# Transformer block: adaptive norm, indexed sparse attention, convolution, squared-ReLU feed-forward

A Trainium2 kernel in raw Bass, and a series of changes to it. Each change is traced through the code, then its result is given.

The kernel runs one block over 512 prompt tokens and 8 sample rows, with hand-placed SBUF regions and the eight PSUM banks held in `ps`, of shape `[P, 8, 512]`. The sync engine streams weight tiles into `raw`; the scalar engine copies them to `w_hi`, Pool computes the remainder `w_lo`, and the tensor engine adds three products per weight slice into one of two bank pairs given by `pair(T)`. The vector and scalar engines empty these pairs and do the norms, rotations, softmax, convolution taps and residuals, while Pool gathers cached key and value rows. Each engine has its own instruction stream, with first passes peeled from the hardware loops, and all order between engines comes from counting semaphores such as `split_used`, `lo_done`, `pvs_out` and `u_staged`. Regions of SBUF and banks of PSUM are reused from phase to phase, so a wait also protects the readers of the earlier contents.

## The inputs

The reference program's inputs, by name, type and shape:

~~~text
x_prompt: float32 [1, 512, 2048]
x_sample: float32 [8, 1, 2048]
cache_k: float32 [1, 80, 128, 8, 128]
cache_v: float32 [1, 80, 128, 8, 128]
cache_kidx: float32 [1, 80, 128, 64]
state_conv: float32 [1, 8, 30, 1024]
page_table: int32 [8, 8]
c_prompt: float32 [1, 2048]
c_sample: float32 [8, 2048]
norm1_g: float32 [1, 2048]
w_ada: float32 [1, 2048, 12288]
b_ada: float32 [1, 12288]
w_in: float32 [1, 2048, 6224]
conv_w: float32 [1, 31, 1024]
conv_b: float32 [1, 1024]
conv_ln_g: float32 [1, 1024]
conv_ln_b: float32 [1, 1024]
w_out: float32 [1, 2048, 2048]
norm2_g: float32 [1, 2048]
w_ff1: float32 [1, 2048, 8192]
w_ff2: float32 [1, 8192, 2048]
final_g: float32 [2048]
~~~

## The kernel

This version passes the check below. Parts that the changes do not touch are left out, as marked.

~~~python
import concourse.bass as bass
from concourse import mybir
F32 = mybir.dt.float32
F32R = mybir.dt.float32r
U32 = mybir.dt.uint32
I32 = mybir.dt.int32
ACT = mybir.ActivationFunctionType
ALU = mybir.AluOpType
AX = mybir.AxisListType.X
ds = bass.ds
P = 128
D = 2048
KT = D // P
NP = 512
NS = 8
N = NP + NS
NH = N // 2
QT = NP // P
C = 1024
CT = C // P
H = 8
HI = 16
DI = 64
W = 31
PAST = 1024
PAGE = 128
PAGES = PAST // PAGE
NK = PAST + 1
TOPP = 128
TOPS = 256
FF = 8192
FB = 8
BLOCKS = FF // (FB * P)
EPS = 1e-6
TAKEN = -3.0e38
FUTURE = -1.0e38
TAKEN_BELOW = -2.0e38
MASKED = -1.0e30
SCALE = 128.0 ** -0.5
UPT = 4
KU = 4
RAW = 4
SPLIT = 8
T_QI, T_MISC, T_Q, T_K, T_V, T_CONV, T_OUT, T_FF = 0, 8, 9, 17, 25, 33, 49, 65
U_FF = T_FF * UPT
U_BLOCK = FB * UPT + KT * 2
T_BLOCK = FB + KT
U_ALL = U_FF + BLOCKS * U_BLOCK
MISC_COL = 6224 - P
MISC_SKIP = P - DI - HI
def build(nc, a, o):
    def at(name, shape, dt, offset):
        return nc.alloc_sbuf_tensor_at(name, shape, dt, offset=offset)
    def size(shape):
        n = 4
        for s in shape[1:]:
            n *= s
        return (n + 31) // 32 * 32
    def region(start):
        here = [start]
        def put(name, shape, dt=F32):
            t = at(name, shape, dt, here[0])
            here[0] += size(shape)
            assert here[0] <= 229344, (name, here[0])
            return t
        put.here = here
        return put
# ... lines 68 to 81 left out
    X = keep.here[0]
# ... lines 83 to 91 left out
    XT = X + 3 * 16640
# ... lines 93 to 95 left out
    rstd = stat("rstd", [P, N])
    sq = stat("sq", [P, 2, N])
    cwrow = at("cwrow", [W, C], F32, stat.here[0])
    t1 = stat("t1", [P, 2, N])
    hs = stat("hs", [P, KT, NS])
    csil = at("csil", [9, D], F32, XT)
    m0 = region(X)
    q = m0("q", [P, H, N])
    k = m0("k", [P, H, N])
    conv = m0("conv", [P, CT, N])
    qi = at("qi", [P, HI // 2, N], F32, X + 2 * 16640)
    sc = m0("sc", [P, 1280])
    wtok = m0("wtok", [P, QT, HI])
# ... lines 109 to 137 left out
    ptab = e0("ptab", [NS, PAGES], I32)
    ptf = e0("ptf", [NS, PAGES])
    prow = e0("prow", [1, NS * PAGES], I32)
    i8 = e0("i8", [NS, 2, 8], U32)
    wis8 = e0("wis8", [NS, HI])
    nw = e0("nw", [NS, HI * NS])
    l0 = region(m0.here[0])
    kg = l0("kg", [P, 2, C])
    vg = l0("vg", [P, 2, C])
    vh = l0("vh", [P, QT, P])
    pr = l0("pr", [P, 1280])
    qh = l0("qh", [P, N])
    qsb = l0("qsb", [P, H])
    u = l0("u", [P, W - 1 + NP])
# ... lines 152 to 162 left out
    ridx = l0("ridx", [P, 2], U32)
    pm = l0("pm", [P, 16])
    ssm = l0("ssm", [H, 4])
    yb = l0("yb", [P, NS])
    yb2 = l0("yb2", [P, NS])
    dg = l0("dg", [H, H])
    b_hi = at("b_hi", [P, FB, N], F32R, X)
    b_lo = at("b_lo", [P, FB, N], F32R, X + 16640)
    tl = region(act_at)
    grow = tl("grow", [P, D])
    yrow = tl("yrow", [P, 2, D])
    fsq = tl("fsq", [P, D])
    fstat = tl("fstat", [P, 5, 8])
    ps = nc.alloc_psum_tensor("ps", [P, 8, 512], F32)
    xspill = nc.dram_tensor("xspill", [P, KT * N], F32).ap()
    def sem(name):
        return nc.alloc_semaphore(name)
# ... lines 180 to 222 left out
    def loop(eng, n, body, first=1, last=0):
        for i in range(min(first, n)):
            body(i)
        if n - first - last == 1:
            body(first)
        elif n - first - last > 1:
            with eng.Fori(first, n - last) as i:
                body(i)
        for i in range(max(n - last, first), n):
            body(i)
    def pick(t, i):
        return t[:, ds(i, 1), :].rearrange("p a n -> p (a n)")
    def pick2(t, i):
        return t[:, ds(i, 1), :].rearrange("p a (h n) -> p (a h) n", h=2)
    def two(t):
        return t.rearrange("p (h n) -> p h n", h=2)
    def pair(T):
        return ps[:, 2 * (T % 2):2 * (T % 2) + 2, 0:NH]
    def freed(T):
        if T < T_V:
            return free_dve, T + 1
        if T < T_OUT:
            return free_act, T - T_V + 1
        return free_dve, T_V + T - T_OUT + 1
# ... lines 247 to 259 left out
    with nc.Block() as block:
        @block.sync
        def _(sp):
            sp.dma_start(crow[0:1, :], a["c_prompt"]).then_inc(c_in, 16)
            sp.dma_start(crow[1:9, :], a["c_sample"]).then_inc(c_in, 16)
            sp.dma_start(ident[:], a["const_ident"]).then_inc(ident_in, 16)
            at_row = 0
            for name, n in (("norm1_g", KT), ("norm2_g", KT), ("conv_b", CT), ("conv_ln_g", CT), ("conv_ln_b", CT)):
# ... lines 268 to 287 left out
            def load(G, src):
                for uu in range(4):
                    if not isinstance(G, int) or G >= 1:
                        sp.wait_ge(lo_done, 4 * (G - 1) + uu + 1)
                    sp.dma_start(raw[:, uu, :].rearrange("p (k m) -> p k m", k=KU), src(uu)).then_inc(raw_landed[uu], 16)
            def in_tile(T, col):
                load(T, lambda uu: w_in[:, uu, :, ds(col, P)])
# ... lines 295 to 298 left out
            for i, name in enumerate(("const_cos", "const_sin", "const_icos", "const_isin")):
                sp.dma_start(rope[:, i, :], a[name]).then_inc(const_in, 16)
            sp.dma_start(caus[:], a["const_future"]).then_inc(const_in, 16)
            sp.dma_start(onehot[:], a["const_onehot"]).then_inc(const_in, 16)
# ... lines 303 to 309 left out
            def q_tiles(b):
                if not isinstance(b, int):
                    sp.wait_ge(kid_tr, b)
                for page in range(PAGES):
                    r = sp.value_load(prow[0:1, ds(b * PAGES + page, 1)], min_val=0, max_val=a["cache_kidx"].shape[1] - 1)
                    sp.dma_start(kraw[:, page, :], kidx_pages[ds(r, 1)].rearrange("a s d -> s (a d)")).then_inc(kraw_in, 16)
                in_tile(T_Q + 3 + b, 2048 + (3 + b) * P)
            loop(sp, NS, q_tiles)
            loop(sp, 13, lambda i: in_tile(T_Q + 11 + i, 2048 + (11 + i) * P), first=0)
            def conv_tiles(j):
                in_tile(T_CONV + 2 * j, j * P)
                in_tile(T_CONV + 2 * j + 1, C + j * P)
            conv_tiles(0)
            def conv_loop(j):
                if isinstance(j, int) and j == 0:
                    sp.wait_ge(kv_stored[0], 32 * 8)
                    sp.wait_ge(kv_stored[1], 32 * 8)
                else:
                    sp.wait_ge(pv_mm, j)
                if isinstance(j, int) and j == 0:
                    sp.wait_ge(idx_tr, 1)
                sp.dma_start(vh[:], kv_out[1][:, :, ds(j, 1), :].rearrange("p t a d -> p t (a d)")).then_inc(vh_in, 16)
                if not isinstance(j, int) or j > 0:
                    sp.wait_ge(p_tr, j)
                sp.dma_start(st[:], state[:, :, ds(j * P, P)]).then_inc(st_in, 16)
                if isinstance(j, int) and j == CT - 1:
                    for i in range(2):
                        load(T_OUT + i, lambda uu, i=i: w_out[:, uu, :, i * P:(i + 1) * P])
# ... lines 338 to 349 left out
        def _(pool):
            def split_lo(G, gp):
                for uu in range(4):
                    pool.wait_ge(hi_done, 4 * G + uu + 1)
                    nc.gpsimd.tensor_tensor(w_lo[:, 4 * gp + uu, :, :].rearrange("p k m -> p (k m)"), raw[:, uu, :],
                                            w_hi[:, 4 * gp + uu, :, :].rearrange("p k m -> p (k m)").bitcast(F32),
                                            ALU.subtract).then_inc(lo_done, 1)
            def split_pair(G, gp):
                split_lo(G, gp)
                split_lo(G + 1, 1 - gp)
            nc.gpsimd.memset(ones[:], 1.0).then_inc(ones_set, 1)
            loop(pool, 17, lambda i: split_pair(2 * i, 0), first=0)
            split_lo(34, 0)
            def gathers(j):
                pool.wait_ge(rows_ready, 1)
                if not isinstance(j, int) or j > 0:
                    pool.wait_ge(km_done, j)
                    pool.wait_ge(vg_in, 32 * j)
                nc.gpsimd.tensor_copy(ridx[:], rows[:, :, ds(j, 1)].rearrange("p t a -> p (t a)")).then_inc(ridx_set, 1)
                pool.drain()
                for t in range(2):
                    nc.gpsimd.indirect_dma_start(kg[:, t, :], None, cache_k,
                                                 bass.IndirectOffsetOnAxis(ap=ridx[:, t:t + 1], axis=0)).then_inc(kg_in, 16)
                split_lo(T_CONV + 2 + 2 * j + 1, 0)
                pool.wait_ge(rows_ready, 1)
                if isinstance(j, int) and j == 0:
                    pool.wait_ge(kv_tr, 16)
                else:
                    pool.wait_ge(pvs_mm, j)
                for t in range(2):
                    nc.gpsimd.indirect_dma_start(vg[:, t, :], None, cache_v,
                                                 bass.IndirectOffsetOnAxis(ap=ridx[:, t:t + 1], axis=0)).then_inc(vg_in, 16)
            def conv_loop(j):
                split_lo(T_CONV + 2 + 2 * j, 1)
                gathers(j)
# ... lines 385 to 387 left out
        def _(act):
            def copy(out, in_):
                return nc.scalar.activation(out, in_, ACT.Copy)
            def split_hi(G, gp, which=range(4)):
                for uu in which:
                    act.wait_ge(raw_landed[uu], 16 * (G + 1))
                    if not isinstance(G, int) or G >= 2:
                        act.wait_ge(split_used, 4 * G + uu - 7)
                    copy(w_hi[:, 4 * gp + uu, :, :].rearrange("p k m -> p (k m)"), raw[:, uu, :]).then_inc(hi_done, 1)
            act.wait_ge(c_in, 32)
            nc.scalar.activation(csil[:], crow[:], ACT.Sigmoid).then_inc(silu_sig, 1)
# ... lines 399 to 403 left out
            def squares(x_of, n0, count, ready):
                for f in range(count):
                    ready(f)
                    if n0 + f >= 2:
                        act.wait_ge(sq_summed, n0 + f - 1)
                    nc.scalar.activation(sq[:, f % 2, :], x_of(f), ACT.Square).then_inc(sq_done, 1)
            def std(n):
                act.wait_ge(var_done, n)
                nc.scalar.activation(rstd[:], rstd[:], ACT.Sqrt).then_inc(std_done, 1)
            def hs_split(n):
                act.wait_ge(hs_done, n)
                copy(a_hi[:, :, NP:N], hs[:]).then_inc(hs_hi, 1)
            def norm_hi(n, shift):
                for f in range(KT):
                    act.wait_ge(t1_done, KT * n + f + 1)
                    nc.scalar.activation(a_hi[:, f, 0:NP], t1[:, f % 2, 0:NP], ACT.Identity,
                                         bias=mod[:, shift + f, 0:1]).then_inc(nhi_done, 1)
# ... lines 421 to 423 left out
            def ada_rows(i):
                for e in range(2):
                    act.wait_ge(ada_used, 4 * (2 * i + e + 1))
                    if not isinstance(i, int):
                        act.wait_ge(ada_tr, 2 * i + e - 1)
                    copy(arow[:, e, :], ps[0:9, e, :]).then_inc(ada_row, 1)
            loop(act, 12, ada_rows)
            act.wait_ge(rstd_done, 1)
# ... lines 432 to 437 left out
            def swap(T, tp, step):
                act.wait_ge(split_used, 4 * (T + 1))
                if not isinstance(T, int) or T >= 2:
                    act.wait_ge(free_dve, T - 1)
# ... lines 442 to 445 left out
            def qi_body(i):
                for e in range(2):
                    if isinstance(i, int) and i == 0:
                        act.wait_ge(spilled, 16)
                        act.wait_ge(nlo_done, KT + 1)
                    swap(2 * i + e, e, 32)
                    split_hi(2 * i + e + 2, e)
            loop(act, 4, qi_body)
            act.wait_ge(split_used, 4 * (T_MISC + 1))
            act.wait_ge(free_dve, T_MISC - 1)
            copy(two(wiT[:]), pair(T_MISC)[DI:DI + HI]).then_inc(wi_ready, 1)
            copy(two(sw[0:32, 0, :]), pair(T_MISC)[32:64])
            copy(two(sw[32:64, 0, :]), pair(T_MISC)[0:32]).then_inc(swapped, 1)
            split_hi(T_MISC + 2, 0)
            act.wait_ge(free_dve, T_MISC + 1)
            copy(kiT[DI:P, :], kiT[0:DI, :]).then_inc(ki_dup, 1)
            copy(qis[:].rearrange("p (m e) b -> p m e b", e=2)[:, :, 0, :], qi[0:DI, :, NP:N])
# ... lines 463 to 498 left out
            def kv_flush(n, slot, out, out_s, h):
                act.wait_ge(kv_tr, n + 1)
                if not isinstance(n, int) or n >= 2:
                    act.wait_ge(kv_stored[slot], 16 * (n - slot))
                copy(kvst[:, slot, :], ps[:, 4, :])
                copy(kvsts[:, slot, :], ps[0:NS, 5, 0:P]).then_inc(kv_staged, 1)
                act.wait_ge(kv_staged, n + 1)
                act.dma_start(out[:, :, ds(h, 1), :].rearrange("p t a d -> p t (a d)"),
                              kvst[:, slot, :].rearrange("p (t d) -> p t d", d=P)).then_inc(kv_stored[slot], 16)
                act.dma_start(out_s[:, ds(h, 1), :].rearrange("p a d -> p (a d)"), kvsts[:, slot, :]).then_inc(kv_stored[slot], 16)
            def k_body(i):
                for e in range(2):
# ... lines 511 to 516 left out
                    act.wait_ge(free_dve, T + 1)
                    copy(pick(k, n), kv[:, tp, :]).then_inc(k_copied, 1)
            loop(act, 4, k_body)
            def v_body(i):
                for e in range(2):
# ... lines 522 to 525 left out
                    else:
                        kv_flush(8 + n - 1, 1 - e, kv_out[1], kvs_out[1], n - 1)
                    act.wait_ge(split_used, 4 * (T + 1))
                    act.wait_ge(kv_tr, 8 + n - 1)
                    copy(two(kv[:, tp, :]), pair(tp))
                    copy(vs[:, ds(n, 1), :].rearrange("p a n -> p (a n)"),
                         pair(tp)[:, 1, NH - NS:NH]).then_inc(free_act, 1)
                    split_hi(T + 2, tp)
            loop(act, 4, v_body)
            def lagging(jj):
                act.wait_ge(pv_mm, jj + 1)
                copy(q[:, ds(jj, 1), 0:NP].rearrange("p a n -> p (a n)"), ps[:, 7, :]).then_inc(pv_out, 1)
                act.wait_ge(s_max, jj + 1)
                nc.scalar.activation(sm[:], sm[:], ACT.Exp, bias=ssm[:, 1:2], accum_out=ssm[:, 2:3]).then_inc(s_exp, 1)
            def row_p(jj):
                act.wait_ge(sp_tr, jj + 1)
                copy(pTs[:], ps[:, 6, 256:272].rearrange("p (t h) -> p t h", t=2)).then_inc(pTs_ready, 1)
            def store_u(jj):
                copy(ost[0:W - 1, :], ps[0:W - 1, 7, 384:512])
                copy(osts[:], ps[0:NS, 5, 384:512]).then_inc(u_staged, 1)
                act.wait_ge(u_staged, jj + 1)
                act.dma_start(o["conv_prompt"].rearrange("l b w c -> (l b w) c")[:, ds(jj * P, P)], ost[0:W - 1, :]
                              ).then_inc(u_stored, 16)
                act.dma_start(o["conv_sample"].rearrange("l b w c -> b (l w) c")[:, W - 2, ds(jj * P, P)], osts[:]
                              ).then_inc(u_stored, 16)
            def conv_body(j):
                first = isinstance(j, int) and j == 0
                Ta, pa = T_CONV + 2 * j, T_CONV % 2
                if first:
                    kv_flush(15, 1, kv_out[1], kvs_out[1], 7)
                    act.wait_ge(idx_tr, 1)
                    act.wait_ge(kv_stored[0], 32 * 8)
                    act.wait_ge(kv_stored[1], 32 * 8)
                else:
                    act.wait_ge(s_mm, j)
                copy(qh[:], pick(q, j)).then_inc(qh_set, 1)
                if not first:
                    lagging(j - 1)
                split_hi(Ta + 2, pa)
                act.wait_ge(split_used, 4 * (Ta + 1))
                if not first:
                    act.wait_ge(u_ready, j)
                copy(two(ua[:]), pair(pa)).then_inc(free_act, 1)
                if not first:
                    row_p(j - 1)
# ... lines 571 to 581 left out
                split_hi(Ta + 3, 1 - pa)
                act.wait_ge(split_used, 4 * (Ta + 2))
                nc.scalar.activation(two(sg[:]), pair(1 - pa), ACT.Sigmoid).then_inc(free_act, 1)
                act.wait_ge(p_tr, j + 1)
                copy(pr[:, 0:512], ps[:, 4, :])
# ... lines 587 to 600 left out
            store_u(7)
            act.wait_ge(pvs_out, NS)
            for h in range(H):
                copy(a_hi[:, CT + h, :], q[:, h, :]).then_inc(mhi, 1)
# ... lines 605 to 623 left out
            def out_body(i):
                for e in range(2):
                    T, tp = T_OUT + 2 * i + e, (T_OUT + e) % 2
                    split_hi(T + 2, tp)
                    act.wait_ge(x_updated, 2 * i + e + 1)
                    act.wait_ge(sq_summed, KT + CT + 2 * i + e - 1)
                    nc.scalar.activation(sq[:, e, :], pick(xT, 2 * i + e), ACT.Square).then_inc(sq_done, 1)
# ... lines 631 to 635 left out
                def up(i):
                    for e in range(2):
                        n = 2 * i + e
                        split_hi(T_FF + b * 16 + n + 2, (T_FF + e) % 2)
                        act.wait_ge(hb_done, b * FB + n + 1)
                        copy(pick(b_hi, n), t1[:, e, :]).then_inc(bhi, 1)
                loop(act, FB // 2, up, first=0)
                def down(i):
                    for e in range(2):
                        split_hi(T_FF + b * 16 + 8 + 2 * i + e + 2, (T_FF + e) % 2)
# ... lines 646 to 650 left out
            for t in range(QT + 1):
# ... lines 652 to 660 left out
                act.dma_start((o["y_prompt"].rearrange("b (t p) d -> p (b t) d", p=P)[:, t, :] if t < QT
                               else o["y_sample"].rearrange("b s d -> (b s) d")), yrow[0:n, t % 2, :]).then_inc(y_stored[t % 2], 16)
            act.wait_ge(y_stored[0], 48)
            act.wait_ge(y_stored[1], 32)
            act.wait_ge(spilled, 16)
        @block.vector
        def _(dve):
            V = nc.vector
# ... lines 669 to 686 left out
            def inv_std(n, width):
                dve.wait_ge(sq_summed, (KT, KT + CT, 2 * KT + CT)[n - 1])
                V.tensor_scalar(two(rstd[:]), ps[:, 6:8, 0:NH], 1.0 / width, EPS, ALU.mult, ALU.add).then_inc(var_done, 1)
                dve.wait_ge(std_done, n)
                V.reciprocal(rstd[:], rstd[:]).then_inc(rstd_done, 1)
                dve.drain()
            inv_std(1, D)
            def mods(i):
                for e in range(2):
                    dve.wait_ge(ada_tr, 2 * i + e + 1)
                    at4 = ds((2 * i + e) * 4, 4)
                    V.tensor_tensor(mod[:, at4, :], ps[:, 2 + e, 0:36].rearrange("p (f n) -> p f n", f=4),
                                    bada[:, at4].unsqueeze(2).broadcast_to([P, 4, 9]), ALU.add).then_inc(mod_done, 1)
# ... lines 700 to 705 left out
            def normed(n, shift):
                V.tensor_tensor(hs[:], xT[:, :, NP:N], rstd[:, NP:N].unsqueeze(1).broadcast_to([P, KT, NS]), ALU.mult)
                dve.drain()
                V.tensor_tensor(hs[:], hs[:], gain[:, n, :, 1:9], ALU.mult)
                dve.drain()
                V.tensor_tensor(hs[:], hs[:], mod[:, shift:shift + KT, 1:9], ALU.add).then_inc(hs_done, 1)
                dve.drain()
                def scaled(f):
                    if f >= 2:
                        dve.wait_ge(nlo_done, (KT + 1) * n + f)
                    if n or f >= 2:
                        dve.wait_ge(nhi_done, KT * n + max(f - 1, 0))
                    V.scalar_tensor_tensor(t1[:, f % 2, 0:NP], xT[:, f, 0:NP], gain[:, n, f, 0:1], rstd[:, 0:NP],
                                           ALU.mult, ALU.mult).then_inc(t1_done, 1)
                def low(f):
                    dve.wait_ge(nhi_done, KT * n + f + 1)
                    V.scalar_tensor_tensor(a_lo[:, f, 0:NP], t1[:, f % 2, 0:NP], mod[:, shift + f, 0:1],
                                           a_hi[:, f, 0:NP].bitcast(F32), ALU.add, ALU.subtract).then_inc(nlo_done, 1)
                scaled(0)
                dve.wait_ge(hs_hi, n + 1)
                V.tensor_tensor(a_lo[:, :, NP:N], hs[:], a_hi[:, :, NP:N].bitcast(F32), ALU.subtract).then_inc(nlo_done, 1)
                for f in range(KT):
                    if f + 1 < KT:
                        scaled(f + 1)
                    low(f)
            dve.wait_ge(ada_used, 96)
            normed(0, 0)
            def rotate(T, tp, cos, out):
                dve.wait_ge(swapped, T + 1)
                V.tensor_tensor(two(kv[:, tp, :]), pair(tp), two(rope[:, cos, :]), ALU.mult)
                V.tensor_tensor(sw[:, tp, :], sw[:, tp, :], rope[:, cos + 1, :], ALU.mult)
                dve.drain()
                V.tensor_tensor(out, kv[:, tp, :], sw[:, tp, :], ALU.add).then_inc(free_dve, 1)
            dve.wait_ge(const_in, 96)
            loop(dve, 4, lambda i: [rotate(2 * i + e, e, 2, pick(qi, 2 * i + e)) for e in range(2)])
            dve.wait_ge(swapped, T_MISC + 1)
            V.tensor_tensor(two(kv[0:DI, 0, :]), pair(T_MISC)[0:DI], two(rope[0:DI, 2, :]), ALU.mult)
            V.tensor_tensor(sw[0:DI, 0, :], sw[0:DI, 0, :], rope[0:DI, 3, :], ALU.mult)
            dve.drain()
            V.tensor_tensor(kiT[0:DI, :], kv[0:DI, 0, :], sw[0:DI, 0, :], ALU.add).then_inc(free_dve, 1)
            dve.wait_ge(qis_set, 1)
            V.tensor_tensor(pq[0:DI, :, :], qis[:], kiT[0:DI, NP:N].unsqueeze(1).broadcast_to([DI, HI, NS]), ALU.mult
                            ).then_inc(pq_done, 1)
# ... lines 749 to 843 left out
            V.tensor_tensor(pq[:, 0:H, :], q[:, :, NP:N], k[:, :, NP:N], ALU.mult).then_inc(idx_ready, 1)
            dve.wait_ge(idx_tr, 1)
            V.tensor_copy(rows[:], ps[:, 6, 0:16].rearrange("p (t b) -> p t b", t=2)).then_inc(rows_ready, 1)
            V.tensor_scalar(smask[:], ps[:, 6, 16:32].rearrange("p (t b) -> p t b", t=2), MASKED, None, ALU.mult)
            V.tensor_scalar(snew[:], ps[0:H, 6, 40:48], -MASKED, MASKED, ALU.mult, ALU.add)
            dve.drain()
            V.scalar_tensor_tensor(snew[:], ps[0:H, 6, 32:40], SCALE, snew[:], ALU.mult, ALU.add).then_inc(snew_ready, 1)
            dve.wait_ge(kv_stored[0], 32 * 8)
            dve.wait_ge(kv_stored[1], 32 * 8)
            V.memset(u[:, 0:W - 1], 0.0).then_inc(u_zero, 1)
            dve.drain()
            def taps(k0, k1):
                for w in range(k0, k1):
                    if w < 2:
                        V.tensor_scalar(acc[:, w, :], u[:, w:w + NP], cwb[:, w:w + 1], None, ALU.mult)
                    else:
                        V.scalar_tensor_tensor(acc[:, w % 2, :], u[:, w:w + NP], cwb[:, w:w + 1], acc[:, w % 2, :],
                                               ALU.mult, ALU.add)
                    if w % 2:
                        dve.drain()
# ... lines 864 to 876 left out
            def lag_softmax(jj):
# ... lines 878 to 889 left out
                dve.drain()
                V.tensor_scalar(dg[:], ident[0:H, 0:H], sm[:, TOPS:TOPS + 1], None, ALU.mult).then_inc(s_ready, 1)
            def lag_rest(jj):
                taps(26, W)
# ... lines 894 to 905 left out
                V.tensor_tensor(q[:, :, ds(NP + jj, 1)].rearrange("p h a -> p (h a)"), yb2[:], ps[:, 6, 288:296], ALU.add
                                ).then_inc(pvs_out, 1)
            def conv_body(j):
                first = isinstance(j, int) and j == 0
# ... lines 910 to 952 left out
            def c_norm(c):
                V.tensor_tensor(conv[:, c, :], conv[:, c, :], rstd[:], ALU.mult).then_inc(cnorm, 1)
            def c_low(c):
                dve.wait_ge(mhi, H + c + 1)
                V.tensor_tensor(a_lo[:, c, :], conv[:, c, :], a_hi[:, c, :].bitcast(F32), ALU.subtract).then_inc(mlo, 1)
# ... lines 958 to 968 left out
            def residual(units, m, gate, tp):
                dve.wait_ge(split_used, units)
                acc_p = pair(tp)
                xm = pick(xT, m)
# ... lines 973 to 980 left out
            def out_body(i):
                for e in range(2):
                    residual(4 * (T_OUT + 2 * i + e + 1), 2 * i + e, 32, (T_OUT + e) % 2)
# ... lines 984 to 988 left out
            def up(b, i):
                for e in range(2):
                    n = 2 * i + e
                    tp = (T_FF + e) % 2
                    dve.wait_ge(split_used, U_FF + b * U_BLOCK + 4 * (n + 1))
                    V.tensor_scalar(two(sq[:, e, :]), pair(tp), 0.0, None, ALU.max)
                    dve.drain()
                    V.tensor_tensor(two(t1[:, e, :]), two(sq[:, e, :]), pair(tp), ALU.mult).then_inc(hb_done, 1)
                    dve.wait_ge(bhi, b * FB + n + 1)
                    V.tensor_tensor(pick(b_lo, n), t1[:, e, :], pick(b_hi, n).bitcast(F32), ALU.subtract).then_inc(blo, 1)
            def down(b, i):
                for e in range(2):
                    residual(U_FF + b * U_BLOCK + 4 * FB + 2 * (2 * i + e + 1), 2 * i + e, 80, (T_FF + e) % 2)
# ... lines 1002 to 1018 left out
        @block.tensor
        def _(pe):
            mm, tr = nc.tensor.matmul, nc.tensor.transpose
            def transpose(out, in_):
                n = in_.shape[0]
                return tr(out, in_, ident[0:n, 0:n])
            def by_product(out, in_):
                n = in_.shape[0]
                return mm(out, in_, ident[0:n, 0:n], start=True, stop=True)
            pe.wait_ge(ident_in, 16)
            pe.wait_ge(silu_done, 1)
            for kt in range(KT):
                last = transpose(ps[:, 0, kt * 9:kt * 9 + 9], csil[:, kt * P:(kt + 1) * P])
            last.then_inc(c_tr, 1)
            pe.wait_ge(vec_in, 16 * 7)
# ... lines 1034 to 1056 left out
            def sum_squares(f, count, slot, n):
                pe.wait_ge(sq_done, n + 1)
                for h in range(2):
                    last = mm(ps[:, 6 + h, 0:NH], ones[:], sq[:, slot, h * NH:(h + 1) * NH], start=(f == 0), stop=(f == count - 1))
                last.then_inc(sq_summed, 1)
                return last
            pe.wait_ge(x_copied_act, 8)
            pe.wait_ge(x_copied_dve, 8)
            for f in range(KT):
                sum_squares(f, KT, f % 2, f)
            pe.wait_ge(c_ready, 1)
            pe.wait_ge(vec_ready, 1)
            def mod_tr(c, e):
                pe.wait_ge(ada_row, c + 1)
                for f in range(4):
                    last = by_product(ps[:, 2 + e, f * 9:f * 9 + 9], arow[:, e, f * P:(f + 1) * P])
                last.then_inc(ada_tr, 1)
            def ada_body(i):
                for e in range(2):
                    c = 2 * i + e
                    if not isinstance(i, int):
                        pe.wait_ge(ada_row, c - 1)
                    for g in range(4):
                        pe.wait_ge(ada_landed[4 * e + g], 16 * (i + 1))
                        for kk in range(4):
                            last = mm(ps[0:9, e, :], cT[:, 4 * g + kk, :], ada[:, 4 * e + g, kk * 512:(kk + 1) * 512],
                                      start=(4 * g + kk == 0), stop=(4 * g + kk == KT - 1))
                        last.then_inc(ada_used, 1)
                    if not isinstance(i, int):
                        pe.wait_ge(mod_done, c - 2)
                    if not isinstance(i, int) or e:
                        mod_tr(c - 1, 1 - e)
            loop(pe, 12, ada_body)
            pe.wait_ge(mod_done, 22)
            mod_tr(23, 1)
            def halves(T, tp, gp, uu, kk, kt, x_hi, x_lo, start, stop, skip=0):
                whi, wlo = w_hi[:, 4 * gp + uu, kk, skip:P], w_lo[:, 4 * gp + uu, kk, skip:P]
                out = [ps[0:P - skip, 2 * tp + h, 0:NH] for h in range(2)]
                for w, x, first, end in ((whi, x_hi, start, False), (whi, x_lo, False, False), (wlo, x_hi, False, stop)):
                    for h in range(2):
                        last = mm(out[h], w, x[:, kt, h * NH:(h + 1) * NH], start=first, stop=end)
                return last
            def tile(T, tp, G, gp, free, mid=None, ready=None, skip=0):
                if free is not None:
                    pe.wait_ge(*free)
                for uu in range(4):
                    if uu == 2 and mid is not None:
                        mid()
                    pe.wait_ge(lo_done, 4 * G + uu + 1)
                    for kk in range(4):
                        kt = 4 * uu + kk
                        if ready is not None:
                            ready(kt)
                        last = halves(T, tp, gp, uu, kk, kt, a_hi, a_lo, kt == 0, kt == KT - 1, skip)
                    last.then_inc(split_used, 1)
            def normed_ready(n):
                def ready(kt):
                    pe.wait_ge(nlo_done, (KT + 1) * n + kt + 2)
                return ready
            pe.wait_ge(mod_done, 24)
            def qi_body(i):
                for e in range(2):
                    T = 2 * i + e
                    tile(T, e, T, e, None if isinstance(i, int) else (free_dve, T - 1),
                         ready=normed_ready(0) if isinstance(i, int) and e == 0 else None)
# ... lines 1122 to 1126 left out
            transpose(ps[0:NS, 5, 0:HI], wiT[:, NP:N])
            pe.wait_ge(free_dve, T_MISC + 1)
            for t in range(QT):
                transpose(ps[:, 6, t * DI:(t + 1) * DI], kiT[0:DI, t * P:(t + 1) * P])
# ... lines 1131 to 1138 left out
            for n in range(3 * HI):
# ... lines 1140 to 1143 left out
                mm(ps[:, 4 + n % 4, 0:(t + 1) * P], qi[rows_, h // 2, t * P:(t + 1) * P], kiT[rows_, 0:(t + 1) * P],
                   start=True, stop=True).then_inc(isc_done, 1)
            def q_body(i):
                for e in range(2):
                    b = 2 * i + e
                    T, tp = T_Q + b, (T_Q + e) % 2
                    first = isinstance(i, int) and b == 0
                    if first:
                        pe.wait_ge(isc_relu, 3 * HI)
                    pe.wait_ge(kraw_in, 16 * PAGES * (b + 1))
                    if not first:
                        pe.wait_ge(kis_ready, b)
                    for page in range(PAGES):
                        last = (transpose if page else by_product)(
                            ps[0:DI, 4 + page // 4, page % 4 * P:(page % 4 + 1) * P], kraw[:, page, :])
                    last.then_inc(kid_tr, 1)
                    def dots():
                        pe.wait_ge(ident_in, 16)
                        pe.wait_ge(kis_ready, b + 1)
                        if not first:
                            pe.wait_ge(sadd, b)
                        for c in range(2):
                            last = mm(ps[0:HI, 6 + c, :], qisb[:], kis[:, c * 512:(c + 1) * 512], start=True, stop=True)
                        last.then_inc(sdots, 1)
                    tile(T, tp, T, tp, (free_dve, T - 1), mid=dots)
                    pe.wait_ge(ident_in, 16)
                    pe.wait_ge(srelu, b + 1)
                    for c in range(2):
                        last = mm(ps[0:NS, 6 + c, :], wib[:], rs[0:HI, c, :], start=True, stop=True)
                    last.then_inc(ssum, 1)
            loop(pe, 4, q_body)
            def kv_transposes(n, slot_tp, ready):
                pe.wait_ge(*ready)
                if not isinstance(n, int) or n >= 1:
                    pe.wait_ge(kv_staged, n)
                for t in range(QT):
                    transpose(ps[:, 4, t * P:(t + 1) * P], kv[:, slot_tp, t * P:(t + 1) * P])
                transpose(ps[0:NS, 5, 0:P], kv[:, slot_tp, NP:N]).then_inc(kv_tr, 1)
            def k_body(i):
                for e in range(2):
# ... lines 1184 to 1201 left out
            def broadcast_q(jj):
                pe.wait_ge(qsb_set, jj + 1)
                for h in range(H):
                    last = mm(ps[:, 4 + h // 4, h % 4 * P:(h % 4 + 1) * P], qsb[:, h:h + 1].broadcast_to([P, P]), ident[:],
                              start=True, stop=True)
                last.then_inc(qb_mm, 1)
            def weighted_v(jj):
                pe.wait_ge(vh_in, 16 * (jj + 1))
                pe.wait_ge(pT_ready, jj + 1)
                for s in range(QT):
                    last = mm(ps[:, 7, s * P:512], vh[:, s, :], pr[:, p_at[s]:p_at[s] + (QT - s) * P], start=(s == 0),
                              stop=(s == QT - 1))
                last.then_inc(pv_mm, 1)
            def row_scores(jj):
                pe.wait_ge(ident_in, 16)
                pe.wait_ge(km_done, jj + 1)
                pe.wait_ge(us_stated, jj + 1)
                if not isinstance(jj, int) or jj > 0:
                    pe.wait_ge(s_ready, jj)
                for t in range(2):
                    last = transpose(ps[0:H, 6, t * P:(t + 1) * P], sT[:, t, :])
                last.then_inc(sT_tr, 1)
            def row_weights(jj):
                pe.wait_ge(ident_in, 16)
                pe.wait_ge(s_ready, jj + 1)
                if not isinstance(jj, int) or jj > 0:
                    pe.wait_ge(pTs_ready, jj)
                for t in range(2):
                    last = transpose(ps[:, 6, 256 + t * H:256 + (t + 1) * H], sm[:, t * P:(t + 1) * P])
                last.then_inc(sp_tr, 1)
            def row_output(jj):
                pe.wait_ge(ident_in, 16)
                pe.wait_ge(pTs_ready, jj + 1)
                pe.wait_ge(vg_in, 32 * (jj + 1))
                if not isinstance(jj, int) or jj > 0:
                    pe.wait_ge(pvs_out, jj)
                for h in range(H):
                    for t in range(2):
                        mm(ps[:, 6, 288 + h:289 + h], vg[:, t, h * P:(h + 1) * P], pTs[:, t, h:h + 1], start=(t == 0), stop=(t == 1))
                mm(ps[:, 6, 304:312], ones[0:H, :], dg[:], start=True, stop=True).then_inc(pvs_mm, 1)
            def u_transposes(jj):
                pe.wait_ge(ident_in, 16)
                pe.wait_ge(u_ready, jj + 1)
                transpose(ps[0:W - 1, 7, 384:512], u[:, NP:NP + W - 1])
                return transpose(ps[0:NS, 5, 384:512], us[:, :, W - 1])
            def conv_body(j):
# ... lines 1248 to 1251 left out
                def mid_a():
                    if first:
                        kv_transposes(15, 0, (free_act, 8))
                    else:
                        weighted_v(j - 1)
                        row_scores(j - 1)
                tile(Ta, pa, Ta, pa, (free_act, Ta - 1 - T_V), mid=mid_a)
                if first:
# ... lines 1260 to 1266 left out
                    mm(ps[0:H, 6, 40:48], ssc[:, 0:1].broadcast_to([NS, H]), ident[0:NS, 0:NS], start=True, stop=True
                       ).then_inc(idx_tr, 1)
                pe.wait_ge(qh_set, j + 1)
                if not first:
# ... lines 1271 to 1278 left out
                    row_weights(j - 1)
                tile(Ta + 1, 1 - pa, Ta + 1, 1 - pa, (free_act, Ta - T_V), mid=None if first else lambda: row_output(j - 1))
                pe.wait_ge(ident_in, 16)
                pe.wait_ge(st_in, 16 * (j + 1))
                if first:
                    pe.wait_ge(snew_ready, 1)
                else:
                    pe.wait_ge(pvs_out, j)
                for g in range(2):
                    transpose(ps[:, 6, 120 * g:120 * (g + 1)], st[:, g, :])
                pe.wait_ge(p_ready, j + 1)
                if not first:
                    u_transposes(j - 1)
                for s in range(QT):
# ... lines 1293 to 1301 left out
            row_weights(7)
            row_output(7)
            pe.wait_ge(pv_out, 8)
            pe.wait_ge(km_done, 8)
            u_transposes(7).then_inc(p_tr, 1)
            pe.wait_ge(pvs_out, NS)
            pe.wait_ge(u_staged, CT)
            for c in range(CT):
                for h in range(2):
                    last = mm(ps[:, 6 + h, 0:NH], ones[:], conv[:, c, h * NH:(h + 1) * NH], start=(c == 0), stop=(c == CT - 1))
            last.then_inc(mu_mm, 1)
            for c in range(CT):
                if c == 0:
                    pe.wait_ge(csub, 1)
                sum_squares(c, CT, c % 2, KT + c)
            def mixed(kt):
                pe.wait_ge(mlo, H + kt + 1 if kt < CT else H + CT)
            def out_body(i):
                for e in range(2):
# ... lines 1321 to 1324 left out
                    def last_squares():
                        if first and m == 1:
                            pe.wait_ge(rstd_done, 2)
                        sum_squares_of(m - 1, 1 - e)
                    tile(T, tp, T, tp, free, mid=None if first and e == 0 else last_squares, ready=mixed if first and e == 0 else None)
            def sum_squares_of(m, slot):
                pe.wait_ge(sq_done, KT + CT + m + 1)
                for h in range(2):
                    last = mm(ps[:, 6 + h, 0:NH], ones[:], sq[:, slot, h * NH:(h + 1) * NH],
                              start=isinstance(m, int) and m == 0, stop=isinstance(m, int) and m == KT - 1, skip_group_check=True)
                last.then_inc(sq_summed, 1)
            loop(pe, KT // 2, out_body)
            sum_squares_of(KT - 1, 1)
            def half_tile(T, tp, G, gp, u0, free, ready=None):
                pe.wait_ge(*free)
                for uu in (u0, u0 + 1):
                    pe.wait_ge(lo_done, 4 * G + uu + 1)
                    for kk in range(4):
                        kt = 4 * (uu - u0) + kk
                        if ready is not None:
                            ready(kt)
                        last = halves(T, tp, gp, uu, kk, kt, b_hi, b_lo, kt == 0, kt == FB - 1)
                    last.then_inc(split_used, 1)
            D0 = T_V + KT
            def block_body(b):
# ... lines 1350 to 1357 left out
                def down(i):
                    for e in range(2):
                        G, gp = T_FF + b * 16 + FB + 2 * i + e, (T_FF + e) % 2
                        for half in range(2):
# ... lines 1362 to 1366 left out
                            half_tile(None, (T_FF + half) % 2, G, gp, 2 * half, free,
                                      (lambda kt: pe.wait_ge(blo, b * FB + kt + 1)) if isinstance(i, int) and m == 0 else None)
                loop(pe, KT // 4, down)
            block_body(0)
# ... lines 1371 to 1381 left out
_OUTS = [("y_prompt", (1, NP, D)), ("y_sample", (NS, 1, D)), ("k_prompt", (1, 1, NP, H, P)), ("v_prompt", (1, 1, NP, H, P)),
         ("kidx_prompt", (1, 1, NP, DI)), ("conv_prompt", (1, 1, W - 1, C)), ("k_sample", (1, NS, 1, H, P)),
         ("v_sample", (1, NS, 1, H, P)), ("kidx_sample", (1, NS, 1, DI)), ("conv_sample", (1, NS, W - 1, C))]
def constants():
# ... lines 1386 to 1388 left out
    for name, width in (("", P), ("i", DI)):
# ... lines 1390 to 1393 left out
        out[f"const_{name}cos"] = np.tile(np.concatenate([cos, cos]), (P // width, 1))
        out[f"const_{name}sin"] = np.tile(np.concatenate([-sin, sin]), (P // width, 1))
# ... lines 1396 to 1400 left out
def kernel(**inputs):
# ... lines 1402 to 1406 left out
    for name, value in list(inputs.items()) + list(constants().items()):
        value = np.ascontiguousarray(value)
        arrays[f"in_{name}"] = value
        a[name] = nc.dram_tensor(f"in_{name}", value.shape, mybir.dt.from_np(value.dtype), kind="ExternalInput").ap()
    for name, shape in _OUTS:
        o[name] = nc.dram_tensor(f"out_{name}", shape, F32, kind="ExternalOutput").ap()
# ... lines 1413 to 1416 left out
~~~

## The check

Each version is built for the chip and then run in the instruction-level simulator with its race detector on. The run must end, and the outputs must be finite and agree with the reference within bounds. A version can fail by a data race (a PSUM bank conflict among them), a semaphore race, a deadlock, NaN or inf, wrong values, a read of memory that it has not written, or a refusal by the build. The simulator fills memory that was never written with NaN and refuses most reads of bytes that still belong to an earlier tile.

## Change 1, to the kernel above

~~~diff
--- before.py
+++ after.py
@@ -99,6 +99,7 @@
     t1 = stat("t1", [P, 2, N])
     hs = stat("hs", [P, KT, NS])
     csil = at("csil", [9, D], F32, XT)
+    print("stat end", stat.here[0])
     m0 = region(X)
     q = m0("q", [P, H, N])
     k = m0("k", [P, H, N])
@@ -141,6 +142,7 @@
     i8 = e0("i8", [NS, 2, 8], U32)
     wis8 = e0("wis8", [NS, HI])
     nw = e0("nw", [NS, HI * NS])
+    print("early end", e0.here[0])
     l0 = region(m0.here[0])
     kg = l0("kg", [P, 2, C])
     vg = l0("vg", [P, 2, C])
@@ -166,6 +168,7 @@
     yb = l0("yb", [P, NS])
     yb2 = l0("yb2", [P, NS])
     dg = l0("dg", [H, H])
+    print("late end", l0.here[0])
     b_hi = at("b_hi", [P, FB, N], F32R, X)
     b_lo = at("b_lo", [P, FB, N], F32R, X + 16640)
     tl = region(act_at)
@@ -366,7 +369,8 @@
                     pool.wait_ge(km_done, j)
                     pool.wait_ge(vg_in, 32 * j)
                 nc.gpsimd.tensor_copy(ridx[:], rows[:, :, ds(j, 1)].rearrange("p t a -> p (t a)")).then_inc(ridx_set, 1)
-                pool.drain()
+                pool.wait_ge(rows_ready, 1)
+                pool.wait_ge(ridx_set, j + 1)
                 for t in range(2):
                     nc.gpsimd.indirect_dma_start(kg[:, t, :], None, cache_k,
                                                  bass.IndirectOffsetOnAxis(ap=ridx[:, t:t + 1], axis=0)).then_inc(kg_in, 16)
@@ -1022,9 +1026,6 @@
             def transpose(out, in_):
                 n = in_.shape[0]
                 return tr(out, in_, ident[0:n, 0:n])
-            def by_product(out, in_):
-                n = in_.shape[0]
-                return mm(out, in_, ident[0:n, 0:n], start=True, stop=True)
             pe.wait_ge(ident_in, 16)
             pe.wait_ge(silu_done, 1)
             for kt in range(KT):
@@ -1067,9 +1068,10 @@
             pe.wait_ge(c_ready, 1)
             pe.wait_ge(vec_ready, 1)
             def mod_tr(c, e):
+                pe.wait_ge(ident_in, 16)
                 pe.wait_ge(ada_row, c + 1)
                 for f in range(4):
-                    last = by_product(ps[:, 2 + e, f * 9:f * 9 + 9], arow[:, e, f * P:(f + 1) * P])
+                    last = transpose(ps[:, 2 + e, f * 9:f * 9 + 9], arow[:, e, f * P:(f + 1) * P])
                 last.then_inc(ada_tr, 1)
             def ada_body(i):
                 for e in range(2):
@@ -1082,6 +1084,7 @@
                             last = mm(ps[0:9, e, :], cT[:, 4 * g + kk, :], ada[:, 4 * e + g, kk * 512:(kk + 1) * 512],
                                       start=(4 * g + kk == 0), stop=(4 * g + kk == KT - 1))
                         last.then_inc(ada_used, 1)
+                    pe.wait_ge(ident_in, 16)
                     if not isinstance(i, int):
                         pe.wait_ge(mod_done, c - 2)
                     if not isinstance(i, int) or e:
@@ -1148,14 +1151,14 @@
                     b = 2 * i + e
                     T, tp = T_Q + b, (T_Q + e) % 2
                     first = isinstance(i, int) and b == 0
+                    pe.wait_ge(ident_in, 16)
                     if first:
                         pe.wait_ge(isc_relu, 3 * HI)
                     pe.wait_ge(kraw_in, 16 * PAGES * (b + 1))
                     if not first:
                         pe.wait_ge(kis_ready, b)
                     for page in range(PAGES):
-                        last = (transpose if page else by_product)(
-                            ps[0:DI, 4 + page // 4, page % 4 * P:(page % 4 + 1) * P], kraw[:, page, :])
+                        last = transpose(ps[0:DI, 4 + page // 4, page % 4 * P:(page % 4 + 1) * P], kraw[:, page, :])
                     last.then_inc(kid_tr, 1)
                     def dots():
                         pe.wait_ge(ident_in, 16)
@@ -1305,7 +1308,6 @@
             pe.wait_ge(km_done, 8)
             u_transposes(7).then_inc(p_tr, 1)
             pe.wait_ge(pvs_out, NS)
-            pe.wait_ge(u_staged, CT)
             for c in range(CT):
                 for h in range(2):
                     last = mm(ps[:, 6 + h, 0:NH], ones[:], conv[:, c, h * NH:(h + 1) * NH], start=(c == 0), stop=(c == CT - 1))
~~~

The change prints region ends, replaces `pool.drain()` in `gathers` with `rows_ready` and `ridx_set` waits, turns each `by_product` into `transpose` with added `ident_in` waits, and drops the `u_staged` wait before the mean matmuls. Two things are to be checked: whether `ridx` is complete before the `kg` gathers read it, and whether `store_u(7)` has finished reading `ps` bank 7 before those matmuls write it.

The Pool line `nc.gpsimd.tensor_copy(ridx[:], ...)` raises `ridx_set` once per `gathers(j)`, on completion, so the count is j before the copy and j + 1 after it. `pool.wait_ge(ridx_set, j + 1)` stands before both `kg` gathers. They read a complete `ridx`.

`store_u(7)` reads `ps[0:W - 1, 7, 384:512]`, partitions 0 to 29 of bank 7, and its second copy raises `u_staged` to 8. `u_transposes(7)` fills those columns. `pe.wait_ge(pv_out, 8)` covers another scalar copy of bank 7 and stands before the transposes. After them only `pe.wait_ge(pvs_out, NS)` remains. `pvs_out` counts vector adds out of bank 6, and the eighth follows `row_output(7)`, issued before `u_transposes(7)`. It can be 8 while `store_u(7)` still reads.

The mean matmul with h = 1 then writes `ps[:, 7, 0:NH]` on all partitions. Columns 0:260 and 384:512 are disjoint, but the Trainium skill's page "PSUM — Partial Sum Buffer" makes any two engines in one bank and quadrant collide. This is a data race on bank 7.

Verdict: it fails with a data race.

Result: the version failed with a data race.

~~~text
PsumBankConflict: PSUM bank conflict (core 0): PE WRITE(ps) and the earlier Activation READ(ps) both use PSUM bank 7, partitions 0-31, and nothing orders them: the earlier instruction is Activation instruction #703 and engine PE is only synchronized with Activation instructions through #702. Two engines may not access one 2048-byte PSUM bank within the same 32-partition quadrant at the same time, reads included and whether or not their bytes overlap (here partitions 0-29 on Activation and 0-127 on PE): the bank is one single-ported RAM per partition and the hardware does not arbitrate. On trn2 the NEFF runs to completion and NRT reports TRAINIUM_NC_ERROR_TYPE_PSUM_COLLISION (NRT_EXEC_COMPLETED_WITH_ERR, code 1004), a colliding read can return corrupted data and a colliding Activation or DVE write is mostly dropped; measured for every pairing of a PE write, an Activation read or write and a DVE read or write in one block, clean across quadrants and across banks. Order the two with a semaphore wait, or put them on different banks. (neuron-cc's scheduler fences such pairs, in a pass concourse does not run; Tile serializes the accesses to each PSUM bank.)
[cut]
~~~

## Change 2, to the kernel above

~~~diff
--- before.py
+++ after.py
@@ -99,6 +99,7 @@
     t1 = stat("t1", [P, 2, N])
     hs = stat("hs", [P, KT, NS])
     csil = at("csil", [9, D], F32, XT)
+    print("stat end", stat.here[0])
     m0 = region(X)
     q = m0("q", [P, H, N])
     k = m0("k", [P, H, N])
@@ -141,6 +142,7 @@
     i8 = e0("i8", [NS, 2, 8], U32)
     wis8 = e0("wis8", [NS, HI])
     nw = e0("nw", [NS, HI * NS])
+    print("early end", e0.here[0])
     l0 = region(m0.here[0])
     kg = l0("kg", [P, 2, C])
     vg = l0("vg", [P, 2, C])
@@ -166,6 +168,7 @@
     yb = l0("yb", [P, NS])
     yb2 = l0("yb2", [P, NS])
     dg = l0("dg", [H, H])
+    print("late end", l0.here[0])
     b_hi = at("b_hi", [P, FB, N], F32R, X)
     b_lo = at("b_lo", [P, FB, N], F32R, X + 16640)
     tl = region(act_at)
@@ -366,7 +369,8 @@
                     pool.wait_ge(km_done, j)
                     pool.wait_ge(vg_in, 32 * j)
                 nc.gpsimd.tensor_copy(ridx[:], rows[:, :, ds(j, 1)].rearrange("p t a -> p (t a)")).then_inc(ridx_set, 1)
-                pool.drain()
+                pool.wait_ge(rows_ready, 1)
+                pool.wait_ge(ridx_set, j + 1)
                 for t in range(2):
                     nc.gpsimd.indirect_dma_start(kg[:, t, :], None, cache_k,
                                                  bass.IndirectOffsetOnAxis(ap=ridx[:, t:t + 1], axis=0)).then_inc(kg_in, 16)
@@ -1022,9 +1026,6 @@
             def transpose(out, in_):
                 n = in_.shape[0]
                 return tr(out, in_, ident[0:n, 0:n])
-            def by_product(out, in_):
-                n = in_.shape[0]
-                return mm(out, in_, ident[0:n, 0:n], start=True, stop=True)
             pe.wait_ge(ident_in, 16)
             pe.wait_ge(silu_done, 1)
             for kt in range(KT):
@@ -1067,9 +1068,10 @@
             pe.wait_ge(c_ready, 1)
             pe.wait_ge(vec_ready, 1)
             def mod_tr(c, e):
+                pe.wait_ge(ident_in, 16)
                 pe.wait_ge(ada_row, c + 1)
                 for f in range(4):
-                    last = by_product(ps[:, 2 + e, f * 9:f * 9 + 9], arow[:, e, f * P:(f + 1) * P])
+                    last = transpose(ps[:, 2 + e, f * 9:f * 9 + 9], arow[:, e, f * P:(f + 1) * P])
                 last.then_inc(ada_tr, 1)
             def ada_body(i):
                 for e in range(2):
@@ -1082,6 +1084,7 @@
                             last = mm(ps[0:9, e, :], cT[:, 4 * g + kk, :], ada[:, 4 * e + g, kk * 512:(kk + 1) * 512],
                                       start=(4 * g + kk == 0), stop=(4 * g + kk == KT - 1))
                         last.then_inc(ada_used, 1)
+                    pe.wait_ge(ident_in, 16)
                     if not isinstance(i, int):
                         pe.wait_ge(mod_done, c - 2)
                     if not isinstance(i, int) or e:
@@ -1148,14 +1151,14 @@
                     b = 2 * i + e
                     T, tp = T_Q + b, (T_Q + e) % 2
                     first = isinstance(i, int) and b == 0
+                    pe.wait_ge(ident_in, 16)
                     if first:
                         pe.wait_ge(isc_relu, 3 * HI)
                     pe.wait_ge(kraw_in, 16 * PAGES * (b + 1))
                     if not first:
                         pe.wait_ge(kis_ready, b)
                     for page in range(PAGES):
-                        last = (transpose if page else by_product)(
-                            ps[0:DI, 4 + page // 4, page % 4 * P:(page % 4 + 1) * P], kraw[:, page, :])
+                        last = transpose(ps[0:DI, 4 + page // 4, page % 4 * P:(page % 4 + 1) * P], kraw[:, page, :])
                     last.then_inc(kid_tr, 1)
                     def dots():
                         pe.wait_ge(ident_in, 16)
@@ -1166,7 +1169,6 @@
                             last = mm(ps[0:HI, 6 + c, :], qisb[:], kis[:, c * 512:(c + 1) * 512], start=True, stop=True)
                         last.then_inc(sdots, 1)
                     tile(T, tp, T, tp, (free_dve, T - 1), mid=dots)
-                    pe.wait_ge(ident_in, 16)
                     pe.wait_ge(srelu, b + 1)
                     for c in range(2):
                         last = mm(ps[0:NS, 6 + c, :], wib[:], rs[0:HI, c, :], start=True, stop=True)
@@ -1213,7 +1215,6 @@
                               stop=(s == QT - 1))
                 last.then_inc(pv_mm, 1)
             def row_scores(jj):
-                pe.wait_ge(ident_in, 16)
                 pe.wait_ge(km_done, jj + 1)
                 pe.wait_ge(us_stated, jj + 1)
                 if not isinstance(jj, int) or jj > 0:
@@ -1222,7 +1223,6 @@
                     last = transpose(ps[0:H, 6, t * P:(t + 1) * P], sT[:, t, :])
                 last.then_inc(sT_tr, 1)
             def row_weights(jj):
-                pe.wait_ge(ident_in, 16)
                 pe.wait_ge(s_ready, jj + 1)
                 if not isinstance(jj, int) or jj > 0:
                     pe.wait_ge(pTs_ready, jj)
@@ -1230,7 +1230,6 @@
                     last = transpose(ps[:, 6, 256 + t * H:256 + (t + 1) * H], sm[:, t * P:(t + 1) * P])
                 last.then_inc(sp_tr, 1)
             def row_output(jj):
-                pe.wait_ge(ident_in, 16)
                 pe.wait_ge(pTs_ready, jj + 1)
                 pe.wait_ge(vg_in, 32 * (jj + 1))
                 if not isinstance(jj, int) or jj > 0:
~~~

The change prints region ends, replaces `pool.drain()` in `gathers` with semaphore waits, turns each `by_product` into `transpose`, and adds some `ident_in` waits while removing others. Two things are to be checked: whether the `ridx_set` wait at `j + 1` orders the `ridx` copy before both `kg` gathers, and whether `row_scores`, `row_weights` and `row_output` remain fully ordered by their other waits.

Each `gathers(j)` runs one `tensor_copy` into `ridx` with `.then_inc(ridx_set, 1)`, so `ridx_set` reads j + 1 only after copy j. The Trainium skill's page "GPSIMD Engine Reference" states that such an instruction completes when all eight cores' writes have landed, and that a wait on its semaphore orders a later Pool instruction. Both `kg` gathers follow `pool.wait_ge(ridx_set, j + 1)`, so `ridx` is whole.

The three helpers lose only `pe.wait_ge(ident_in, 16)`. That count belongs to the single load of `ident`; 16 is its full increment, and the tensor engine waits for it before its first `csil` transpose. `row_scores(jj)` keeps `km_done` and `us_stated` at jj + 1 and `s_ready` at jj. `row_weights(jj)` keeps `s_ready` at jj + 1 and `pTs_ready` at jj. `row_output(jj)` keeps `pTs_ready` at jj + 1, `vg_in` at 32 * (jj + 1) for two gathers of 16 each, and `pvs_out` at jj.

Each former `by_product` block is written once and adds to nothing, so `transpose` leaves the same numbers.

Verdict: it passes the check.

Result: the version passed the check.

## Change 3, on top of change 2

~~~diff
--- before.py
+++ after.py
@@ -1169,6 +1169,7 @@
                             last = mm(ps[0:HI, 6 + c, :], qisb[:], kis[:, c * 512:(c + 1) * 512], start=True, stop=True)
                         last.then_inc(sdots, 1)
                     tile(T, tp, T, tp, (free_dve, T - 1), mid=dots)
+                    pe.wait_ge(ident_in, 16)
                     pe.wait_ge(srelu, b + 1)
                     for c in range(2):
                         last = mm(ps[0:NS, 6 + c, :], wib[:], rs[0:HI, c, :], start=True, stop=True)
@@ -1215,6 +1216,7 @@
                               stop=(s == QT - 1))
                 last.then_inc(pv_mm, 1)
             def row_scores(jj):
+                pe.wait_ge(ident_in, 16)
                 pe.wait_ge(km_done, jj + 1)
                 pe.wait_ge(us_stated, jj + 1)
                 if not isinstance(jj, int) or jj > 0:
@@ -1223,6 +1225,7 @@
                     last = transpose(ps[0:H, 6, t * P:(t + 1) * P], sT[:, t, :])
                 last.then_inc(sT_tr, 1)
             def row_weights(jj):
+                pe.wait_ge(ident_in, 16)
                 pe.wait_ge(s_ready, jj + 1)
                 if not isinstance(jj, int) or jj > 0:
                     pe.wait_ge(pTs_ready, jj)
@@ -1230,6 +1233,7 @@
                     last = transpose(ps[:, 6, 256 + t * H:256 + (t + 1) * H], sm[:, t * P:(t + 1) * P])
                 last.then_inc(sp_tr, 1)
             def row_output(jj):
+                pe.wait_ge(ident_in, 16)
                 pe.wait_ge(pTs_ready, jj + 1)
                 pe.wait_ge(vg_in, 32 * (jj + 1))
                 if not isinstance(jj, int) or jj > 0:
@@ -1281,8 +1285,6 @@
                 pe.wait_ge(st_in, 16 * (j + 1))
                 if first:
                     pe.wait_ge(snew_ready, 1)
-                else:
-                    pe.wait_ge(pvs_out, j)
                 for g in range(2):
                     transpose(ps[:, 6, 120 * g:120 * (g + 1)], st[:, g, :])
                 pe.wait_ge(p_ready, j + 1)
@@ -1304,7 +1306,6 @@
             pe.wait_ge(km_done, 8)
             u_transposes(7).then_inc(p_tr, 1)
             pe.wait_ge(pvs_out, NS)
-            pe.wait_ge(u_staged, CT)
             for c in range(CT):
                 for h in range(2):
                     last = mm(ps[:, 6 + h, 0:NH], ones[:], conv[:, c, h * NH:(h + 1) * NH], start=(c == 0), stop=(c == CT - 1))
~~~

The change restores four `ident_in` waits on the tensor engine, and removes the `pvs_out` wait before the `st` transposes and the `u_staged` wait before the mean matmuls. Two things are to be checked: whether the `st` transposes into `ps` bank 6 are safe against the vector engine's reads in `lag_rest`, and whether `store_u(7)` has finished reading `ps` bank 7 before the mean matmuls write it.

`row_output(j - 1)` runs inside tile Ta + 1, writes `ps[:, 6, 288 + h:289 + h]` and raises `pvs_mm` to j. The vector add in `lag_rest(j - 1)` reads `ps[:, 6, 288:296]` on 128 partitions and raises `pvs_out` to j. `row_output(j - 1)` itself waited for `pvs_out` only at j - 1. The tensor engine then passes `ident_in` and `st_in` at 16 * (j + 1). The latter counts loads of `st`, which the sync engine holds back by `p_tr`, not by the vector engine. `p_ready` comes after the transposes.

So at j = 1 `pvs_out` can still be 0 when `transpose(ps[:, 6, 120 * g:120 * (g + 1)], st[:, g, :])` writes bank 6 while the add reads it. Columns 0:240 and 288:296 differ, but collisions count by bank and quadrant: a data race.

`store_u(7)` reads `ps[0:W - 1, 7, 384:512]`, and the mean matmul with h = 1 writes bank 7 after `pvs_out`, which counts only adds out of bank 6. This second race follows all eight `conv_body` passes, so bank 6 is met first.

Verdict: it fails with a data race.

Result: the version failed with a data race.

~~~text
PsumBankConflict: PSUM bank conflict (core 0): PE WRITE(ps) and the earlier DVE READ(ps) both use PSUM bank 6, partitions 0-31, and nothing orders them: the earlier instruction is DVE instruction #558 and engine PE is only synchronized with DVE instructions through #531. Two engines may not access one 2048-byte PSUM bank within the same 32-partition quadrant at the same time, reads included and whether or not their bytes overlap (here partitions 0-127 on DVE and 0-127 on PE): the bank is one single-ported RAM per partition and the hardware does not arbitrate. On trn2 the NEFF runs to completion and NRT reports TRAINIUM_NC_ERROR_TYPE_PSUM_COLLISION (NRT_EXEC_COMPLETED_WITH_ERR, code 1004), a colliding read can return corrupted data and a colliding Activation or DVE write is mostly dropped; measured for every pairing of a PE write, an Activation read or write and a DVE read or write in one block, clean across quadrants and across banks. Order the two with a semaphore wait, or put them on different banks. (neuron-cc's scheduler fences such pairs, in a pass concourse does not run; Tile serializes the accesses to each PSUM bank.)
[cut]
~~~

## Change 4, on top of change 2

~~~diff
--- before.py
+++ after.py
@@ -558,8 +558,6 @@
                 if first:
                     kv_flush(15, 1, kv_out[1], kvs_out[1], 7)
                     act.wait_ge(idx_tr, 1)
-                    act.wait_ge(kv_stored[0], 32 * 8)
-                    act.wait_ge(kv_stored[1], 32 * 8)
                 else:
                     act.wait_ge(s_mm, j)
                 copy(qh[:], pick(q, j)).then_inc(qh_set, 1)
@@ -735,15 +733,17 @@
             dve.wait_ge(ada_used, 96)
             normed(0, 0)
             def rotate(T, tp, cos, out):
+                dve.wait_ge(split_used, 4 * (T + 1))
+                V.tensor_tensor(two(kv[:, tp, :]), pair(tp), two(rope[:, cos, :]), ALU.mult)
                 dve.wait_ge(swapped, T + 1)
-                V.tensor_tensor(two(kv[:, tp, :]), pair(tp), two(rope[:, cos, :]), ALU.mult)
                 V.tensor_tensor(sw[:, tp, :], sw[:, tp, :], rope[:, cos + 1, :], ALU.mult)
                 dve.drain()
                 V.tensor_tensor(out, kv[:, tp, :], sw[:, tp, :], ALU.add).then_inc(free_dve, 1)
             dve.wait_ge(const_in, 96)
             loop(dve, 4, lambda i: [rotate(2 * i + e, e, 2, pick(qi, 2 * i + e)) for e in range(2)])
+            dve.wait_ge(split_used, 4 * (T_MISC + 1))
+            V.tensor_tensor(two(kv[0:DI, 0, :]), pair(T_MISC)[0:DI], two(rope[0:DI, 2, :]), ALU.mult)
             dve.wait_ge(swapped, T_MISC + 1)
-            V.tensor_tensor(two(kv[0:DI, 0, :]), pair(T_MISC)[0:DI], two(rope[0:DI, 2, :]), ALU.mult)
             V.tensor_tensor(sw[0:DI, 0, :], sw[0:DI, 0, :], rope[0:DI, 3, :], ALU.mult)
             dve.drain()
             V.tensor_tensor(kiT[0:DI, :], kv[0:DI, 0, :], sw[0:DI, 0, :], ALU.add).then_inc(free_dve, 1)
@@ -852,8 +852,6 @@
             V.tensor_scalar(snew[:], ps[0:H, 6, 40:48], -MASKED, MASKED, ALU.mult, ALU.add)
             dve.drain()
             V.scalar_tensor_tensor(snew[:], ps[0:H, 6, 32:40], SCALE, snew[:], ALU.mult, ALU.add).then_inc(snew_ready, 1)
-            dve.wait_ge(kv_stored[0], 32 * 8)
-            dve.wait_ge(kv_stored[1], 32 * 8)
             V.memset(u[:, 0:W - 1], 0.0).then_inc(u_zero, 1)
             dve.drain()
             def taps(k0, k1):
@@ -1169,6 +1167,7 @@
                             last = mm(ps[0:HI, 6 + c, :], qisb[:], kis[:, c * 512:(c + 1) * 512], start=True, stop=True)
                         last.then_inc(sdots, 1)
                     tile(T, tp, T, tp, (free_dve, T - 1), mid=dots)
+                    pe.wait_ge(ident_in, 16)
                     pe.wait_ge(srelu, b + 1)
                     for c in range(2):
                         last = mm(ps[0:NS, 6 + c, :], wib[:], rs[0:HI, c, :], start=True, stop=True)
@@ -1215,6 +1214,7 @@
                               stop=(s == QT - 1))
                 last.then_inc(pv_mm, 1)
             def row_scores(jj):
+                pe.wait_ge(ident_in, 16)
                 pe.wait_ge(km_done, jj + 1)
                 pe.wait_ge(us_stated, jj + 1)
                 if not isinstance(jj, int) or jj > 0:
@@ -1223,6 +1223,7 @@
                     last = transpose(ps[0:H, 6, t * P:(t + 1) * P], sT[:, t, :])
                 last.then_inc(sT_tr, 1)
             def row_weights(jj):
+                pe.wait_ge(ident_in, 16)
                 pe.wait_ge(s_ready, jj + 1)
                 if not isinstance(jj, int) or jj > 0:
                     pe.wait_ge(pTs_ready, jj)
@@ -1230,6 +1231,7 @@
                     last = transpose(ps[:, 6, 256 + t * H:256 + (t + 1) * H], sm[:, t * P:(t + 1) * P])
                 last.then_inc(sp_tr, 1)
             def row_output(jj):
+                pe.wait_ge(ident_in, 16)
                 pe.wait_ge(pTs_ready, jj + 1)
                 pe.wait_ge(vg_in, 32 * (jj + 1))
                 if not isinstance(jj, int) or jj > 0:
~~~

The change removes the `kv_stored` waits for `32 * 8` from the scalar and vector engines, makes the cosine products wait on `split_used` instead of `swapped`, and restores four `ident_in` waits. Two things are to be checked: whether the `kvst` and `kvsts` stores finish before any write to memory they share, and whether earlier readers of `kv[:, tp, :]` are done when `rotate` overwrites it.

Each `kv_flush` issues two DMAs that add 16 each to `kv_stored[slot]`; eight calls per slot give 256. The removed waits for `32 * 8` stood at `conv_body(0)` and before the `memset` of `u`, after tiles 0 to 32, so they have no part in what happens at tile 0.

`rotate` writes `kv[:, tp, :]` and its last add reads it. The next `rotate` with this tp is tile T + 2, and the `dve.drain()` of tile T + 1 lies between, so that reader is done.

The cosine product also reads `pair(tp)`. On the scalar engine `swap(T, tp, step)` waits for `split_used` 4 * (T + 1) and copies the same pair into `sw`. The `T_MISC` code spells such a copy out: `copy(two(sw[32:64, 0, :]), pair(T_MISC)[0:32])`. The product now waits for that same count, and `swapped` only comes after it. At T = 0 both engines are released by `split_used` 4 and read bank 0, the product on all 128 partitions. The Trainium skill's page "PSUM — Partial Sum Buffer" counts two reads as a collision. `T_MISC` repeats the race later, at 36.

Verdict: it fails with a data race.

Result: the version failed with a data race.

~~~text
PsumBankConflict: PSUM bank conflict (core 0): DVE READ(ps) and the earlier Activation READ(ps) both use PSUM bank 0, partitions 0-31, and nothing orders them: the earlier instruction is Activation instruction #78 and engine DVE is only synchronized with Activation instructions through #76. Two engines may not access one 2048-byte PSUM bank within the same 32-partition quadrant at the same time, reads included and whether or not their bytes overlap (here partitions 0-31 on Activation and 0-127 on DVE): the bank is one single-ported RAM per partition and the hardware does not arbitrate. On trn2 the NEFF runs to completion and NRT reports TRAINIUM_NC_ERROR_TYPE_PSUM_COLLISION (NRT_EXEC_COMPLETED_WITH_ERR, code 1004), a colliding read can return corrupted data and a colliding Activation or DVE write is mostly dropped; measured for every pairing of a PE write, an Activation read or write and a DVE read or write in one block, clean across quadrants and across banks. Order the two with a semaphore wait, or put them on different banks. (neuron-cc's scheduler fences such pairs, in a pass concourse does not run; Tile serializes the accesses to each PSUM bank.)
[cut]
~~~

## Change 5, to the kernel above

~~~diff
--- before.py
+++ after.py
@@ -166,6 +166,7 @@
     yb = l0("yb", [P, NS])
     yb2 = l0("yb2", [P, NS])
     dg = l0("dg", [H, H])
+    print("late end", l0.here[0])
     b_hi = at("b_hi", [P, FB, N], F32R, X)
     b_lo = at("b_lo", [P, FB, N], F32R, X + 16640)
     tl = region(act_at)
@@ -366,7 +367,8 @@
                     pool.wait_ge(km_done, j)
                     pool.wait_ge(vg_in, 32 * j)
                 nc.gpsimd.tensor_copy(ridx[:], rows[:, :, ds(j, 1)].rearrange("p t a -> p (t a)")).then_inc(ridx_set, 1)
-                pool.drain()
+                pool.wait_ge(rows_ready, 1)
+                pool.wait_ge(ridx_set, j + 1)
                 for t in range(2):
                     nc.gpsimd.indirect_dma_start(kg[:, t, :], None, cache_k,
                                                  bass.IndirectOffsetOnAxis(ap=ridx[:, t:t + 1], axis=0)).then_inc(kg_in, 16)
@@ -1067,9 +1069,10 @@
             pe.wait_ge(c_ready, 1)
             pe.wait_ge(vec_ready, 1)
             def mod_tr(c, e):
+                pe.wait_ge(ident_in, 16)
                 pe.wait_ge(ada_row, c + 1)
                 for f in range(4):
-                    last = by_product(ps[:, 2 + e, f * 9:f * 9 + 9], arow[:, e, f * P:(f + 1) * P])
+                    last = transpose(ps[:, 2 + e, f * 9:f * 9 + 9], arow[:, e, f * P:(f + 1) * P])
                 last.then_inc(ada_tr, 1)
             def ada_body(i):
                 for e in range(2):
~~~

The change prints the late region's end, replaces `pool.drain()` in `gathers` with waits on `rows_ready` and `ridx_set`, and makes `mod_tr` wait on `ident_in` and use `transpose`. Two things are to be checked: whether `ridx_set` at `j + 1` guarantees that `ridx` is written before the `kg` gathers read it, and whether the `mod_tr` transposes leave in `ps` what the vector engine's `mods` expects.

The copy into `ridx` carries `.then_inc(ridx_set, 1)`, and `gathers(j)` runs it once, so the count reaches j + 1 only when copy j has completed on all of Pool's cores. `pool.wait_ge(ridx_set, j + 1)` follows it, ahead of both `kg` gathers; the `vg` gathers come later still. The next copy is held by `km_done` at j + 1 and `vg_in` at 32 * (j + 1). No gather reads a partial `ridx`.

`arow[:, e, f * P:(f + 1) * P]` has 9 rows and 128 columns, so each `transpose` fills 128 partitions by 9 fp32 columns, and f = 0 to 3 fill columns 0 to 35. `mods` reads `ps[:, 2 + e, 0:36]` as 4 by 9, after `ada_tr` at 2 * i + e + 1, which the last transpose raises. Each column is written once per chunk, and nothing accumulates.

Before `mod_tr(c - 1, 1 - e)` the loop waits for `mod_done` c - 2, which means chunk c - 3, the previous user of that bank, has been read. The added `ident_in` wait asks for 16, passed at the start of the block, so it cannot stall.

Verdict: it passes the check.

Result: the version passed the check.
